# A change to a kernel

A Trainium2 kernel in Tile. Each change is traced through the code before it is run; then its result is given, and at the end why.

## The inputs

From the reference program:

~~~python
D_MODEL = 1024
BATCH = 1
SEQ = 512
DEPTH = 2
N_MIXERS = 2
D_PLE = 256
D_FF = 2816
RMS_EPS = 1e-6
SSD_EXPAND = 2
SSD_D_INNER = SSD_EXPAND * D_MODEL
SSD_HEAD_DIM = 64
SSD_HEADS = SSD_D_INNER // SSD_HEAD_DIM
SSD_GROUPS = 8
SSD_D_STATE = 128
SSD_CONV = 5
SSD_CHUNK = 128
SSD_BC = SSD_GROUPS * SSD_D_STATE
SSD_CONV_DIM = SSD_D_INNER + 4 * SSD_BC
SSD_IN_DIM = SSD_D_INNER + SSD_CONV_DIM + 2 * SSD_HEADS
GRID_W = 64
NA_HEAD_DIM = 64
NA_HEADS = D_MODEL // NA_HEAD_DIM
NA_WIN_ROWS = 8
NA_WIN_COLS = 16
NA_QBLOCK_COLS = 16
NA_KBLOCK_COLS = NA_QBLOCK_COLS + NA_WIN_COLS
NA_RPB_ROWS = 2 * NA_WIN_ROWS - 1
NA_RPB_COLS = 2 * NA_WIN_COLS - 1
N_SSD_LAYERS = (DEPTH + 1) // 2
N_NA_LAYERS = DEPTH // 2
kernel_name = "bidir_hybrid_ssd_natten_macaron"
~~~

The reference program's inputs, by name, type and shape:

~~~text
x: float32 [1, 512, 1024]
p: float32 [2, 1, 512, 256]
ffn1_norm: float32 [2, 1024]
ffn1_w_gu: float32 [2, 1024, 5632]
ffn1_w_down: float32 [2, 2816, 1024]
mix_norm: float32 [2, 1024]
ffn2_norm: float32 [2, 1024]
ffn2_w_gu: float32 [2, 1024, 5632]
ffn2_w_down: float32 [2, 2816, 1024]
ple_norm: float32 [2, 1024]
ple_w_gate: float32 [2, 1024, 1024]
ple_w_proj: float32 [2, 256, 1024]
ple_post_norm: float32 [2, 1024]
ssd_w_in: float32 [1, 1024, 8256]
ssd_conv_w: float32 [1, 5, 6144]
ssd_conv_b: float32 [1, 6144]
ssd_dt_bias: float32 [1, 2, 32]
ssd_a_log: float32 [1, 2, 32]
ssd_d: float32 [1, 32]
ssd_norm: float32 [1, 2048]
ssd_w_out: float32 [1, 2048, 1024]
na_w_qkv: float32 [1, 1024, 3072]
na_q_norm: float32 [1, 64]
na_k_norm: float32 [1, 64]
na_rpb: float32 [1, 16, 15, 31]
na_w_out: float32 [1, 1024, 1024]
~~~

## The kernel

This version passes the check below. Parts that the changes do not touch are left out, as marked.

~~~python
from contextlib import ExitStack
import concourse.bass as bass
import concourse.tile as tile
from concourse import mybir
from concourse._compat import with_exitstack
F32 = mybir.dt.float32
F32R = mybir.dt.float32r
I32 = mybir.dt.int32
AF = mybir.ActivationFunctionType
ALU = mybir.AluOpType
AX = mybir.AxisListType
P = 128
T = 512
D = 1024
KD = D // P
DEPTH = 2
FF = 2816
NF = FF // P
FIRST = ((0, 6), (6, 10), (10, 14), (14, 18), (18, 22))
OTHERS = ((0, 4), (4, 8), (8, 12), (12, 16), (16, 22))
HT = T // 2
EPS = 1e-6
NH = 32
NG = 8
NC = T // P
NEG = -1.0e30
SCRATCH = 1024
FILL = 12288 - 10016
C_G1, C_GM, C_G2, C_GP, C_GQ = 0, 16, 32, 48, 64
C_SN = 80
C_D = 96
C_CW = 112
C_CB = 352
C_DTB, C_NQ, C_NK = 400, 401, 402
C_N = 403
M_LE, M_GE, M_GT, M_LT, M_ID, M_BLK, M_SEL = 0, 128, 256, 384, 512, 640, 768
M_N = 896
KC0 = (0, 8, 24, 32)
VAR = (0, 1, 1, 2)
TURN = (0, 3, 1, 5, 2, 4, 6)
# ... lines 41 to 57 left out
def trunk(ctx, tc, A, out):
    nc = tc.nc
    v, s, g, te, sy = nc.vector, nc.scalar, nc.gpsimd, nc.tensor, nc.sync
    cp = ctx.enter_context(tc.tile_pool(name="cp", bufs=1))
    sp = ctx.enter_context(tc.tile_pool(name="sp", bufs=12))
    fp = ctx.enter_context(tc.tile_pool(name="fp", bufs=1))
    v.memset(fp.tile([P, FILL // 4], F32, name="fill")[:, :1], 0.0)
    wp = ctx.enter_context(tc.tile_pool(name="wp", bufs=4))
    bp = ctx.enter_context(tc.tile_pool(name="bp", bufs=1))
    ps = ctx.enter_context(tc.tile_pool(name="ps", bufs=2, space=bass.MemoryType.PSUM))
    dp = ctx.enter_context(tc.tile_pool(name="dp", bufs=1, space=bass.MemoryType.DRAM))
    uid = [0]
    def nm(t):
        uid[0] += 1
        return f"{t}{uid[0]}"
    def sm(shape, dt=F32):
        return sp.tile([P] + list(shape), dt, name=nm("sm"), tag="sm", bufs=12)
    def slot(tag, bufs):
        return lambda dt=F32: bp.tile([P, T], dt, name=nm(tag), tag=tag, bufs=bufs)
    hs, t2, sc, sq = slot("hs", 8), slot("t2", 7), slot("sc", 15), slot("sq", 4)
    def md(dt=F32):
        return bp.tile([P, 2, T], dt, name=nm("md"), tag="md", bufs=24)
    def xa(dt=F32R):
        return md(dt)
    def rt(dt=F32):
        return bp.tile([P, T], dt, name=nm("rt"), tag="rt", bufs=3)
    def bank(tag, bufs):
        return ps.tile([P, T], F32, name=nm("ps"), tag=tag, bufs=bufs)
    mm_bank = lambda: bank("mm", 5)
    px_bank = lambda: bank("px", 3)
    cst = cp.tile([P, C_N], F32, name="cst")
    h = [hs() for _ in range(KD)]
    msk = cp.tile([P, M_N], F32, name="msk")
    ones_d = cp.tile([P, P], F32, name="ones_d")
    v.memset(ones_d, 1.0 / D)
    mean = {}
    for scale in (1.0, 4.0, 0.5):
        mean[scale] = cp.tile([P, P], F32R, name=f"mean{len(mean)}")
        s.mul(out=mean[scale], in_=ones_d, mul=scale)
    idle = ps.tile([P, T], F32, name="idle", tag="px", bufs=3)
    for _ in range(14):
        te.matmul(out=idle[:, :P], lhsT=ones_d, rhs=ones_d, start=True, stop=True)
    warm = cp.tile([P, 1], F32, name="warm")
    ident = msk[:, M_ID:M_ID + P]
    def col(i):
        return cst[:, i:i + 1]
    def park(k):
        hd = dp.tile([P, T], F32, name=nm("hd"))
        sy.dma_start(out=hd, in_=h[k])
        h[k] = None
        return hd
    def fetch(k, hd):
        h[k] = hs()
        sy.dma_start(out=h[k], in_=hd)
# ... lines 112 to 119 left out
                def ahead(p, i_):
                    if i_ == 0:
                        yield "g", [gw[p - plain // 2, x, y] for x, y in ((1, 0), (0, 0), (1, 1), (0, 1))]
                    yield "s", (p, i_)
# ... lines 124 to 161 left out
    def load_unit():
        src, tag = loads.pop(0)
        raw = wp.tile([P, 1024], F32, name=nm("wr"), tag="wr", bufs=4) if tag == "wr" else wide()
        n = src.shape[-1]
        sy.dma_start(out=raw[:, :n], in_=src)
        raws.append((raw, n, tag))
        waiting[tag] += 1
    def take():
        if not raws:
            load_unit()
        raw, n, tag = raws.pop(0)
        waiting[tag] -= 1
        return raw, n
    def top_up():
        while loads and waiting[loads[0][1]] < {"wr": 3, "md": 2}[loads[0][1]]:
            load_unit()
    def split_raw(raw, n):
        hi = wp.tile([P, 1024], F32R, name=nm("wh"), tag="wh", bufs=3)
        splits.append(s.copy(out=hi[:, :n], in_=raw[:, :n]))
        lo = wp.tile([P, 1024], F32R, name=nm("wl"), tag="wl", bufs=3)
        v.tensor_sub(out=lo[:, :n], in0=raw[:, :n], in1=hi[:, :n])
        ready.append((hi, lo))
    def wide():
        return md().rearrange("p a b -> p (a b)")
# ... lines 186 to 213 left out
    def unit(last=False):
        while (not last or not ready) and len(ready) < 3 and prep_next():
            pass
        return ready.pop(0)
    def ahead(norm):
        with tc.issue_after(norm.ss.last.ins):
            for _ in range(4):
                prep_next()
    def part(xp, x, cols):
        return xp[x][:, cols] if isinstance(xp, tuple) else xp[:, x, cols]
    def gemm(pt, w, pairs, first=True, last=True, off=0, cols=slice(0, T), behind=False):
        hi, lo = w
        n = len(pairs)
        for k, xp in enumerate(pairs):
            sl = slice((off + k) * P, (off + k + 1) * P)
            m = te.matmul(out=pt, lhsT=hi[:, sl], rhs=part(xp, 0, cols), start=first and k == 0, stop=False)
            if behind and k == 0:
                tc.keep_in_program_order(m)
            te.matmul(out=pt, lhsT=hi[:, sl], rhs=part(xp, 1, cols), start=False, stop=False)
            gemm.last = te.matmul(out=pt, lhsT=lo[:, sl], rhs=part(xp, 0, cols), start=False,
                                  stop=last and k == n - 1)
# ... lines 235 to 252 left out
    def split(dst, src, gain):
        if gain is None:
            cast = s.copy(out=dst[:, 0, :], in_=src)
            split.low = v.tensor_sub(out=dst[:, 1, :], in0=src, in1=dst[:, 0, :])
        else:
            cast = s.activation(out=dst[:, 0, :], in_=src, func=AF.Copy, scale=gain)
            split.low = v.scalar_tensor_tensor(out=dst[:, 1, :], in0=src, scalar=gain, in1=dst[:, 0, :],
                                               op0=ALU.mult, op1=ALU.subtract)
        return cast
    def newton_rsqrt(m, y, a):
        v.tensor_scalar(out=y.bitcast(I32), in0=m.bitcast(I32), scalar1=1, scalar2=None, op0=ALU.arith_shift_right)
        v.tensor_scalar(out=y.bitcast(I32), in0=y.bitcast(I32), scalar1=-1, scalar2=0x5F3759DF,
                        op0=ALU.mult, op1=ALU.add)
        for _ in range(3):
            v.tensor_mul(out=a, in0=y, in1=y)
            v.scalar_tensor_tensor(out=a, in0=a, scalar=-0.5, in1=m, op0=ALU.mult, op1=ALU.mult)
            last = v.scalar_tensor_tensor(out=y, in0=a, scalar=1.5, in1=y, op0=ALU.add, op1=ALU.mult)
        return last
    def seeded_rsqrt(m, y, a):
        s.activation(out=y, in_=m, func=AF.Ln)
        s.activation(out=y, in_=y, func=AF.Exp, scale=-0.5)
        s.activation(out=a, in_=y, func=AF.Square)
        v.scalar_tensor_tensor(out=a, in0=a, scalar=-0.5, in1=m, op0=ALU.mult, op1=ALU.mult)
        v.scalar_tensor_tensor(out=y, in0=a, scalar=1.5, in1=y, op0=ALU.add, op1=ALU.mult)
    class SumSq:
        def __init__(self):
            self.acc = None
        def add(self, src, fast=False):
            q = sq()
            s.activation(out=q, in_=src, func=AF.Square)
            if self.acc is None:
                self.acc = q
            else:
                (v if fast else g).tensor_add(out=self.acc, in0=self.acc, in1=q)
        def begin(self, scale=1.0, eps=EPS, behind=None):
            self.scale, self.hi, self.lo = scale, sq(F32R), rt(F32R)
            cast = s.copy(out=self.hi, in_=self.acc)
            with tc.issue_after((behind or cast).ins):
                s.preload_act_table_set("natural_log_exp_and_others")
            self.last = v.scalar_tensor_tensor(out=self.lo, in0=self.acc, scalar=eps * D / (scale * P), in1=self.hi,
                                               op0=ALU.add, op1=ALU.subtract)
        def spread(self, follows=None):
# ... lines 295 to 301 left out
            if follows is not None:
                with tc.issue_after(square.ins):
                    s.preload_act_table(follows)
            v.scalar_tensor_tensor(out=a, in0=a, scalar=-0.5, in1=pt, op0=ALU.mult, op1=ALU.mult)
            v.scalar_tensor_tensor(out=y, in0=a, scalar=1.5, in1=y, op0=ALU.add, op1=ALU.mult)
            self.y = y
        def end(self):
            return self.y
    class Norm:
        def __init__(self, gain, alloc=xa):
            self.gain = gain
            self.alloc = alloc
            self.ss = SumSq()
            self.pairs = []
        def prep(self, k, count=True):
            pr = self.alloc()
            self.last_cast = split(pr, h[k], col(self.gain + k))
            self.pairs.append(pr)
            if count:
                self.count(k)
        def count(self, k, fast=False):
            self.ss.add(h[k], fast=fast or k == KD - 1)
        def begin(self, half=False):
            if half:
                self.ss.begin(4.0, 4.0 * EPS)
            else:
                self.ss.begin()
        def spread(self, follows):
            self.ss.spread(follows)
        def end(self):
            return self.ss.end()
    def ffn(norm, nxt, between=None, first=None, at=4):
        R = [None]
        mids = {}
        held = []
        def mid():
            norm.begin()
            ahead(norm)
# ... lines 340 to 373 left out
        def activate(f, pg, pu):
            gm = t2()
            v.tensor_mul(out=gm, in0=pg, in1=R[0])
            s.activation(out=gm, in_=gm, func=AF.Silu)
            um = t2()
            v.tensor_mul(out=um, in0=pu, in1=R[0])
            v.tensor_mul(out=um, in0=um, in1=gm)
            m = md(F32R)
            split(m, um, None)
            mids[f] = m
        xs = [[None] * 4 for _ in range(7)]
        spare = []
        def sc_r():
            return bp.tile([P, T], F32R, name=nm("sc"), tag="sc", bufs=15)
# ... lines 388 to 407 left out
            def room():
                if kk < 3:
                    return sc_r(), sc_r()
                m = md(F32R)
                return m[:, 0, :], m[:, 1, :]
# ... lines 413 to 447 left out
            def whole(to, more=False):
                for j in range(2):
                    o = to[:, j * HT:(j + 1) * HT]
                    if more:
                        v.tensor_add(out=o, in0=pt[j][:, HT:], in1=o)
                    else:
                        s.copy(out=o, in_=pt[j][:, HT:])
                    v.tensor_add(out=o, in0=pt[j][:, :HT], in1=o)
# ... lines 456 to 478 left out
        def halve(hl, x, c):
            x = x.rearrange("p (j t) -> p j t", j=2)
            s.copy(out=hl[0][:, :, c], in_=x)
            v.tensor_sub(out=hl[1][:, :, c], in0=x, in1=hl[0][:, :, c])
# ... lines 483 to 538 left out
        def finish():
            r3 = ss.end()
            for n in range(KD):
                pp[n] = (pp[n], r3)
        yield pp, (lambda: ss.begin(4.0, 4.0 * EPS)), ss.spread, finish
    def ple(l, norm, pp, nxt):
        halves = (slice(0, T // 2), slice(T // 2, T))
        def gate(n, pt, R, cs):
            if isinstance(pp[n], tuple):
                p_, r3 = pp[n]
                tc.keep_in_program_order(
                    v.scalar_tensor_tensor(out=p_, in0=p_, scalar=col(C_GQ + 8 * l + n), in1=r3, op0=ALU.mult,
                                           op1=ALU.mult))
                pp[n] = p_
            u = t2()[:, cs]
            v.tensor_mul(out=u, in0=pt, in1=R[:, cs])
            s.activation(out=u, in_=u, func=AF.Tanh)
            v.scalar_tensor_tensor(out=u, in0=u, scalar=1.0, in1=pp[n][:, cs], op0=ALU.add, op1=ALU.mult)
            v.tensor_add(out=h[n][:, cs], in0=h[n][:, cs], in1=u)
        R = None
        for n in range(KD):
# ... lines 560 to 578 left out
            if n == 1:
                R = norm.end()
# ... lines 581 to 585 left out
    def ssd(norm, nxt):
        ccw = cp.tile([P, 288], F32, name="ccw")
        v.tensor_scalar(out=ccw, in0=cst[:, C_CW:C_CW + 288], scalar1=0.5, scalar2=None, op0=ALU.mult)
        ea = cp.tile([P, 64], F32, name="ea")
        sy.dma_start(out=ea, in_=A["alog"].to_broadcast([P, 64]))
        ones_t = cp.tile([P, P], F32, name="ones_t")
# ... lines 592 to 601 left out
        R = norm.end()
# ... lines 603 to 607 left out
        cdec = cp.tile([P, 3, 2, 32], F32, name="cdec")
        crow = dp.tile([2, NH, T], F32, name="crow")
        vrow = dp.tile([2, NH, T], F32, name="vrow")
# ... lines 611 to 665 left out
            def lines(to, x):
                for c in range(NC):
                    sy.dma_start(out=to[:, :, cs(c)].rearrange("d h t -> h d t"),
                                 in_=rowt[c * 32:(c + 1) * 32, x:x + 256].rearrange("h (d t) -> h d t", d=2))
# ... lines 670 to 673 left out
        ydram = dp.tile([16, P, T], F32, name="ydram")
        ss = SumSq()
        def conv(src, ct, dst):
            a = t2()
            w = lambda j: ccw[:, j * 48 + ct:j * 48 + ct + 1]
            conv.tap = s.activation(out=a, in_=src, func=AF.Identity, scale=w(2), bias=ccw[:, 240 + ct:241 + ct])
            for j in (0, 1, 3, 4):
                o = j - 2
# ... lines 682 to 684 left out
            th = t2()
            with tc.issue_after(steps.log.ins):
                conv.tanh = s.activation(out=th, in_=a, func=AF.Tanh)
            v.scalar_tensor_tensor(out=dst, in0=th, scalar=1.0, in1=a, op0=ALU.add, op1=ALU.mult)
        def project(gi):
            bt, ct_, xt, zt = md(), md(), md(), md()
            cts = (16 + gi, 32 + gi, 24 + gi, 40 + gi, 2 * gi, 2 * gi + 1)
            dsts = (bt[:, 0], bt[:, 1], ct_[:, 0], ct_[:, 1], xt[:, 0], xt[:, 1])
            due = []
            for i in range(8):
                raw = gi == 0 and i < 3
                if gi == 0 and i == 0:
                    pt = pt0
                else:
                    pt, w = mm_bank(), unit()
                    c = 6 if gi == 0 and i == 6 else KD
                    gemm(pt, w, (norm.pairs if raw else xn)[:c], last=c == KD)
                    if c < KD:
                        with tc.issue_after(gemm.last.ins):
                            next(sizes)
                        gemm(pt, w, xn[c:], first=False, off=c)
                if gi > 1 and i == 0:
                    yield
                if i < 6:
                    if raw:
                        xb = t2()
                        v.tensor_mul(out=xb, in0=pt, in1=R)
                        pt = xb
                    due.append((pt, cts[i], dsts[i]))
                while len(due) > (2 if gi == 0 and i < 5 else 0):
                    conv(*due.pop(0))
                if i > 5:
                    th = t2()
                    s.activation(out=th, in_=pt, func=AF.Tanh, scale=0.5)
                    v.scalar_tensor_tensor(out=zt[:, i - 6, :], in0=th, scalar=1.0, in1=pt, op0=ALU.add, op1=ALU.mult)
                yield bt, ct_, xt, zt
        def bc4(ap):
            return ap.unsqueeze(2).to_broadcast([P, 4, 64])
        def f4(ap):
            return ap.rearrange("p (a b) -> p a b", a=4)
        cs = lambda c: slice(c * P, (c + 1) * P)
        def expo(gi, j):
            hd, dr = 4 * gi + j // 2, j % 2
            cb = hs()
            sy.dma_start(out=cb, in_=crow[dr, hd:hd + 1, :].to_broadcast([P, T]))
            e = sc()
            for c in range(NC):
                s.activation(out=e[:, cs(c)], in_=cb[:, cs(c)], func=AF.Relu, scale=-1.0,
                             bias=cum[:, dr, c, hd:hd + 1])
            for c in range(NC):
                s.activation(out=e[:, cs(c)], in_=e[:, cs(c)], func=AF.Exp, scale=-1.0,
                             bias=dtk[:, c, 64 + dr * 32 + hd:65 + dr * 32 + hd])
            return e
        def spaced(j):
            with tc.issue_after(conv.tap.ins):
                return expo(0, j)
        def scan(gi, bt, ct_, xt, zt, e0):
            h0 = 4 * gi
            es = list(e0)
            def need(n):
                while len(es) <= min(7, n + (gi == 0)):
                    es.append(spaced(len(es)) if gi == 0 else expo(gi, len(es)))
            def masked(j):
                g.tensor_mul(out=es[j], in0=es[j], in1=cbm[j % 2])
                if j % 2:
                    g.tensor_add(out=es[j - 1], in0=es[j - 1], in1=es[j])
            tok = []
            for c in range(NC):
                pt = px_bank() if c % 2 == 0 else mm_bank()
                srcs = [xt[:, 0], xt[:, 1]] + [bt[:, dr] for dr in range(2) if c != 3 - 3 * dr]
                w_ = P * len(srcs)
                for i, src in enumerate(srcs):
                    te.transpose(out=pt[:, cs(i)], in_=src[:, cs(c)], identity=ident)
                if c % 2 == 0:
                    tk = md()
                copied[:] = [s.copy(out=tk[:, c % 2, :w_], in_=pt[:, :w_])]
                tok.append(tk[:, c % 2, :])
            if gi == NG - 1:
                yield
            cbm = []
            for dr in range(2):
                pt = (mm_bank if gi and dr == 0 else px_bank)()
                for c in range(NC):
                    te.matmul(out=pt[:, cs(c)], lhsT=bt[:, dr, cs(c)], rhs=ct_[:, dr, cs(c)], start=True, stop=True)
                m = sc()
                mk = (M_LE, M_GE)[dr]
                v.tensor_mul(out=m.rearrange("p (c q) -> p c q", c=NC), in0=pt.rearrange("p (c q) -> p c q", c=NC),
                             in1=msk[:, mk:mk + P].unsqueeze(1).to_broadcast([P, NC, P]))
                cbm.append(m)
            need(1)
            yield
            xds = []
            for st in range(3):
                xd = sc()
                for dr in range(2):
                    c = st if dr == 0 else 3 - st
                    dl = slice(dr * 256, (dr + 1) * 256)
                    g.tensor_mul(out=f4(xd[:, dl]), in0=f4(tok[c][:, :256]), in1=bc4(dte[:, dr, c, h0:h0 + 4]))
                xds.append(xd)
            masked(0)
            masked(1)
            need(2)
            masked(2)
            yield
            final = gi == NG - 1
            need(3)
            masked(3)
            if final:
                need(4)
                masked(4)
            yield
            prev = []
            for st in range(3):
                if st % 2 == 0:
                    pv = md()
                dst = pv[:, st % 2, :]
                xd = xds[st]
                pt = px_bank()
                for dr in range(2):
                    c = st if dr == 0 else 3 - st
                    dl = slice(dr * 256, (dr + 1) * 256)
                    te.matmul(out=pt[:, dl], lhsT=tok[c][:, 256 + P * (st and dr):384 + P * (st and dr)], rhs=xd[:, dl],
                              start=True, stop=True)
                if st == 0:
                    s.copy(out=dst, in_=pt)
                else:
                    for dr in range(2):
                        dl = slice(dr * 256, (dr + 1) * 256)
                        v.tensor_mul(out=f4(dst[:, dl]), in0=f4(prev[-1][:, dl]), in1=bc4(cdec[:, st, dr, h0:h0 + 4]))
                    v.tensor_add(out=dst, in0=dst, in1=pt)
                prev.append(dst)
            for j in (5, 6) if final else (4,):
                need(j)
                masked(j)
            yield
            def within(j):
                pd = px_bank()
                for c in range(NC):
                    for hh in range(2):
                        o = (2 * j + hh) * 64
                        te.matmul(out=pd[hh * 64:(hh + 1) * 64, cs(c)], lhsT=tok[c][:, o:o + 64],
                                  rhs=es[4 * j + 2 * hh][:, cs(c)], start=c == 0, stop=c == NC - 1)
                y = sc()
                v.scalar_tensor_tensor(out=y, in0=xt[:, j, :], scalar=col(C_D + 2 * gi + j), in1=pd,
                                       op0=ALU.mult, op1=ALU.add)
                return y
            def across(j):
                res = []
                for dr in range(2):
                    po = (px_bank, mm_bank)[dr]()
                    vb = hs()
                    for hh in range(2):
                        hd = h0 + 2 * j + hh
                        sy.dma_start(out=vb[hh * 64:(hh + 1) * 64, :],
                                     in_=vrow[dr, hd:hd + 1, :].to_broadcast([64, T]))
                    cc = (1, 2, 3) if dr == 0 else (0, 1, 2)
                    for c in cc:
                        st = c - 1 if dr == 0 else 2 - c
                        o = dr * 256 + j * P
                        te.matmul(out=po[:, cs(c)], lhsT=prev[st][:, o:o + P], rhs=ct_[:, dr, cs(c)],
                                  start=True, stop=True)
                    rg = slice(cc[0] * P, (cc[-1] + 1) * P)
                    v.tensor_mul(out=vb[:, rg], in0=po[:, rg], in1=vb[:, rg])
                    res.append((rg, vb))
                return res
            def gated(j, y, parts):
                for rg, vb in parts:
                    g.tensor_add(out=y[:, rg], in0=y[:, rg], in1=vb[:, rg])
                def finish():
                    v.tensor_mul(out=y, in0=y, in1=zt[:, j, :])
                    ss.add(y)
                    if gi == NG - 1:
                        late.append(y)
                    else:
                        sy.dma_start(out=ydram[2 * gi + j], in_=y)
                if gi == NG - 1:
                    finish()
                else:
                    pending.append(finish)
            if final:
                y = within(0)
                need(7)
                masked(7)
                yield
                gated(0, y, across(0))
                parts = across(1)
                yield
                gated(1, within(1), parts)
                yield
                return
            need(5)
            masked(5)
            yield
            need(6)
            masked(6)
            yield
            need(7)
            masked(7)
            parts = [across(j) for j in range(2)]
            yield
            ys = [within(j) for j in range(2)]
            for j in range(2):
                gated(j, ys[j], parts[j])
            yield
        late, pending = [], []
        rows = {}
        def row(k, pr):
            if k in rows:
                return rows.pop(k)
            yt = pr[:, 1, :].bitcast(F32)
            sy.dma_start(out=yt, in_=ydram[k])
            return yt
        def early_rows():
            for k in range(6):
                rows[k] = t2()
                sy.dma_start(out=rows[k], in_=ydram[k])
            for k in (6, 7):
                held_[k] = md(F32R)
                rows[k] = row(k, held_[k])
        def later_rows():
            for k in range(8, 14):
                rows[k] = t2()
                sy.dma_start(out=rows[k], in_=ydram[k])
        held_, row_cast, casts = {}, [], {}
        copied = []
        def pairs_of(ks):
            res = []
            for k in ks:
                pr = held_.pop(k) if k in held_ else md(F32R)
                yt = row(k, pr) if k < 14 else late[k - 14]
                cast = casts[k] = split(pr, yt, col(C_SN + k))
                if k < 6:
                    row_cast[:] = [cast, split.low]
                res.append(pr)
            return res
        parts = []
        def out_half():
            two = [(mm_bank(), unit()) for _ in range(2)]
            for d in range(KD):
                if d < 2:
                    for k in range(4 * d, 4 * d + 4):
                        for pt, w in two:
                            gemm(pt, w, prs[k:k + 1], first=k == 0, last=k == 7, off=k)
                    done_ = [pt for pt, _ in two] if d else []
                else:
                    done_ = [mm_bank()]
                    gemm(done_[0], unit(), prs)
                for pt in done_:
                    if len(parts) % 2 == 0:
                        m = md()
                    s.copy(out=m[:, len(parts) % 2, :], in_=pt)
                    parts.append(m[:, len(parts) % 2, :])
                yield
        sizes = steps()
        for i, cur in enumerate(project(0)):
            if i == 1:
                next(sizes)
        e0 = [expo(0, 0)]
        next(sizes)
        def count(gi, i):
            if gi == NG - 1:
                return 1
            if gi:
                return int(0 < i < 7)
            return (0, 0, 1, 1, 1, 1, 2, 1)[i]
        before = None
        for gi in range(NG):
            beside = project(gi + 1) if gi + 1 < NG else out_half()
            sn = scan(gi, *cur, e0)
            if gi == NG - 1:
                prs = pairs_of(range(2))
                next(before)
                next(sn)
                prs += pairs_of(range(2, 8))
            if gi:
                if gi < NG - 1:
                    next(beside)
                    next(before)
                next(sn)
            for i, r in enumerate(beside):
                cur = r
                while pending:
                    with tc.issue_after((row_cast if gi == NG - 1 else copied)[0].ins):
                        if gi == NG - 1:
                            with tc.issue_after(row_cast[1].ins):
                                pending.pop(0)()
                        else:
                            pending.pop(0)()
                if gi == 0 and i == 1:
                    e0.append(spaced(1))
                for _ in range(count(gi, i)):
                    next(sn, None)
                if i == 1 and gi == NG - 1:
                    later_rows()
                if i == 5 and gi == NG - 2:
                    early_rows()
                if i == 6 and gi + 1 < NG:
                    e0 = [expo(gi + 1, 0)]
            before = sn
        prs = pairs_of(range(8, 16))
        ss.begin(0.5, 4.0 * EPS, casts[15])
        for d in range(KD):
            pt, w = mm_bank(), unit(d == KD - 1)
            gemm(pt, w, prs[:1], last=False)
            if d == 0:
                ss.spread()
                r2 = ss.end()
            old = sc()
            sy.dma_start(out=old, in_=hd[d])
            gemm(pt, w, prs[1:], first=False, off=1)
            h[d] = hs()
            u = t2()
            grid = "p (r c) -> p r c"
            by_column = h[d].rearrange("p (c r) -> p r c", c=64)
            if d < KD - 1:
                v.tensor_add(out=u, in0=pt, in1=parts[d])
                v.tensor_mul(out=u, in0=u, in1=r2)
                v.tensor_add(out=by_column, in0=old.rearrange(grid, c=64), in1=u.rearrange(grid, c=64))
            else:
                v.tensor_mul(out=u, in0=parts[d], in1=r2)
                v.tensor_add(out=by_column, in0=old.rearrange(grid, c=64), in1=u.rearrange(grid, c=64))
                w = t2()
                v.tensor_mul(out=w.rearrange("p (c r) -> p r c", c=64), in0=pt.rearrange(grid, c=64),
                             in1=r2.rearrange(grid, c=64))
                v.tensor_add(out=h[d], in0=h[d], in1=w)
            nxt(d)
    def attention(norm, nxt):
        hd = [park(k) for k in range(KD)]
        gqk = cp.tile([P, 1], F32, name="gqk")
        v.scalar_tensor_tensor(out=gqk, in0=col(C_NQ), scalar=0.125, in1=col(C_NK), op0=ALU.mult, op1=ALU.mult)
        kz, stacked = [], {}
        R = None
        sel_ = sc(F32R)
        sel = sel_[:, :P]
        s.copy(out=sel, in_=msk[:, M_SEL:M_SEL + P])
        def stack(src, a):
            kt = md(F32R)
            for x in range(2):
                sy.dma_start(out=kt[x * 64:(x + 1) * 64].bitcast(F32), in_=src[a * 64:(a + 1) * 64])
            return kt
        unlaid = []
        def lay(j, kn):
            if j < 2:
                stacked[j] = [stack(kn.bitcast(F32), a) for a in range(2)]
            else:
                kz[j] = dp.tile([P, 2, T], F32, name=nm("kd"))
                sy.dma_start(out=kz[j], in_=kn.bitcast(F32))
        def keys(js):
            nonlocal R
            raw, sq_, wait = [], [], []
            for j in js:
                if j == 7:
                    yield
                if j == 0:
                    pts = [mm_bank(), mm_bank()]
                    side_by_side(pts, norm.pairs, norm.begin, 7)
                    wait += enumerate(pts)
                if j < 2:
                    continue
                pt = mm_bank()
                if j == 2:
                    w = unit()
                    norm.spread(None)
                    R = norm.end()
                    gemm(pt, w, norm.pairs)
                else:
                    gemm(pt, unit(), norm.pairs)
                if j == 4:
                    yield
                wait.append((j, pt))
                while wait:
                    i, p = wait.pop(0)
                    if i % 2 == 0:
                        kt = md()
                    kj = kt[:, i % 2, :]
                    v.tensor_mul(out=kj, in0=p, in1=R)
                    q, qh, ql = t2(), sc(F32R), sc(F32R)
                    s.activation(out=q, in_=kj, func=AF.Square)
                    s.copy(out=qh, in_=q)
                    g.tensor_sub(out=ql, in0=q, in1=qh)
                    sq_ += [(i, qh), (i, ql)]
                    raw.append(kj)
            yield
            kst = px_bank()
            with tc.issue_after(gemm.last.ins):
                for n, (j, q) in enumerate(sq_):
                    o = 16 * j + 2 * js[0]
                    te.matmul(out=kst[:8], lhsT=sel[:, o:o + 8], rhs=q, start=n == 0, stop=n == 7)
                m, rk, ra = sc(), sc(), sc()
                v.tensor_scalar(out=m[:8], in0=kst[:8], scalar1=EPS, scalar2=None, op0=ALU.add)
            yield
            seeded_rsqrt(m[:8], rk[:8], ra[:8])
            rkd = dp.tile([8, T], F32, name=nm("rkd"))
            sy.dma_start(out=rkd, in_=rk[:8])
            yield
            for i in range(4):
                rb = sc()
                for a in range(2):
                    r_ = slice(a * 64, (a + 1) * 64)
                    sy.dma_start(out=rb[r_], in_=rkd[2 * i + a:2 * i + a + 1, :].to_broadcast([64, T]))
                if js[0]:
                    yield
                v.scalar_tensor_tensor(out=rb, in0=raw[i], scalar=gqk, in1=rb, op0=ALU.mult, op1=ALU.mult)
                kn = md(F32R)
                split(kn, rb, None)
                j = js[0] + i
                kz.append(None)
                if j == 0 or j > 3:
                    lay(j, kn)
                else:
                    unlaid.append((j, kn))
                if js[0]:
                    yield
            yield
        made = {}
        def half_gemm(pt, w, half):
            gemm(pt, w, norm.pairs[4 * half:4 * half + 4], first=half == 0, last=half == 1, off=4 * half,
                 behind=True)
        def project(j):
            bt, bu = md().rearrange("p x (y k) -> p (x y) k", y=2), sq().rearrange("p (x k) -> p x k", x=2)
            sy.dma_start(out=bt, in_=A["bias"][j, :, :4, :])
            sy.dma_start(out=bu, in_=A["bias"][j, :, 4:, :])
            bias = [[(bt[:, n] if n < 4 else bu[:, n - 4]) for n in range(3 * a, 3 * a + 3)] for a in range(2)]
            pt, w = mm_bank(), unit()
            half_gemm(pt, w, 0)
            yield
            half_gemm(pt, w, 1)
            qb = t2()
            v.tensor_mul(out=qb, in0=pt, in1=R)
            qq = sc()
            s.activation(out=qq, in_=qb, func=AF.Square)
            qs = [bp.tile([P, T], F32R, name=nm("hs"), tag="hs", bufs=8) for _ in range(2)]
            s.copy(out=qs[0], in_=qb)
            v.tensor_sub(out=qs[1], in0=qb, in1=qs[0])
            qk = []
            for a in range(2):
                r_ = slice(a * 64, (a + 1) * 64)
                qt = bp.tile([P, T], F32R, name=nm("hs"), tag="hs", bufs=8)
                for x in range(2):
                    c_ = slice(x * 64, (x + 1) * 64)
                    sy.dma_start(out=qt[c_].bitcast(F32), in_=qs[x][r_].bitcast(F32))
                qk.append((qt, stacked.get(j, [None] * 2)[a] or stack(kz[j], a)))
            while unlaid:
                lay(*unlaid.pop(0))
            yield
            pt, w = mm_bank(), unit()
            half_gemm(pt, w, 0)
            pq = px_bank()
            for b in range(4):
                te.matmul(out=pq[:, 2 * b:2 * b + 2], lhsT=qq[:, b * P:(b + 1) * P], rhs=msk[:, M_BLK:M_BLK + P:64],
                          start=True, stop=True)
            mq, rq = sm([8]), sm([8])
            v.tensor_scalar(out=mq, in0=pq[:, :8], scalar1=EPS, scalar2=None, op0=ALU.add)
            newton_rsqrt(mq, rq, sm([8]))
            yield
            half_gemm(pt, w, 1)
            vt = t2()
            v.tensor_mul(out=vt, in0=pt, in1=R)
            made[j] = (bias, qk, rq, vt)
            yield
        opr = [None] * 8
        def attend(j):
            bias, qk, rq, vt = made.pop(j)
            st, pT = {}, {}
            def scores(bs):
                pscore = [px_bank() for _ in range(2)]
                for n, b in enumerate(bs):
                    for (qt, kt), p in zip(qk, pscore):
                        for y in range(2):
                            te.matmul(out=p[:, n * 256:(n + 1) * 256], lhsT=qt[:, b * P:(b + 1) * P],
                                      rhs=kt[:, y, KC0[b] * 8:KC0[b] * 8 + 256], start=y == 0 and n == 0,
                                      stop=y == 1 and n == 1)
                for n, b in enumerate(bs):
                    soften(b, [p[:, n * 256:(n + 1) * 256] for p in pscore])
            def soften(b, pscore):
                x = st[b] = sc()
                for a in range(2):
                    sl = slice(a * 256, (a + 1) * 256)
                    v.scalar_tensor_tensor(out=x[:, sl], in0=pscore[a], scalar=rq[:, 2 * b + a:2 * b + a + 1],
                                           in1=bias[a][VAR[b]], op0=ALU.mult, op1=ALU.add)
                mx, su = sm([2]), sm([2])
                v.tensor_reduce(out=mx, in_=x.rearrange("p (a k) -> p a k", a=2), axis=AX.X, op=ALU.max)
                v.tensor_scalar(out=mx, in0=mx, scalar1=-1.0, scalar2=None, op0=ALU.mult)
                for a in range(2):
                    sl = slice(a * 256, (a + 1) * 256)
                    s.activation(out=x[:, sl], in_=x[:, sl], func=AF.Exp, bias=mx[:, a:a + 1],
                                 accum_out=su[:, a:a + 1])
                v.reciprocal(out=su, in_=su)
                for a in range(2):
                    sl = slice(a * 256, (a + 1) * 256)
                    if a:
                        v.tensor_scalar(out=x[:, sl], in0=x[:, sl], scalar1=su[:, a:a + 1], scalar2=None, op0=ALU.mult)
                    else:
                        s.activation(out=x[:, sl], in_=x[:, sl], func=AF.Copy, scale=su[:, a:a + 1])
            vk_ = md()
            def values(half):
                pv = px_bank()
                for i in range(4):
                    b, u = 2 * half + i // 2, i % 2
                    k0 = KC0[b] * 8 + u * P
                    te.transpose(out=pv[:, i * P:(i + 1) * P], in_=vt[:, k0:k0 + P], identity=ident)
                s.copy(out=vk_[:, half, :], in_=pv)
            vk = vk_.rearrange("p x (i d) -> p (x i) d", d=P)
            def turn(b):
                pp = (px_bank, mm_bank)[b % 2]()
                x = st.pop(b)
                for i in range(4):
                    te.transpose(out=pp[:, i * P:(i + 1) * P], in_=x[:, i * P:(i + 1) * P], identity=ident)
                y = pT[b] = sc()
                s.copy(out=y, in_=pp)
            def weigh(po):
                for b in range(3, -1, -1):
                    y = pT.pop(b)
                    for u in range(2):
                        for a in range(2):
                            i = 2 * a + u
                            te.matmul(out=po[a * 64:(a + 1) * 64, b * P:(b + 1) * P],
                                      lhsT=vk[:, 2 * b + u, a * 64:(a + 1) * 64], rhs=y[:, i * P:(i + 1) * P],
                                      start=b == 3 and u == 0, stop=b == 0 and u == 1)
# ... lines 1204 to 1219 left out
        def out_start():
            for d in range(4):
                pt, w = mm_bank(), unit()
                gemm(pt, w, opr[:3], last=False, behind=True)
                yield
                gemm(pt, w, opr[3:6], first=False, last=False, off=3, behind=True)
                outs.append((pt, w))
                yield
# ... lines 1228 to 1261 left out
    begun = [(loads.pop(0)[0], wp.tile([P, 1024], F32, name=nm("wr"), tag="wr", bufs=4)) +
# ... lines 1263 to 1267 left out
    def half(x):
        return slice(512 * x, 512 * x + 512)
    def bring(u, x):
        sy.dma_start(out=begun[u][1][:, half(x)], in_=begun[u][0][:, half(x)])
    def cut(u, x):
        src, raw, hi, lo = begun[u]
        cast = s.copy(out=hi[:, half(x)], in_=raw[:, half(x)])
        v.tensor_sub(out=lo[:, half(x)], in0=raw[:, half(x)], in1=hi[:, half(x)])
        return cast
# ... lines 1277 to 1290 left out
    def first(pts, pairs):
# ... lines 1292 to 1303 left out
        prep_next()
        with tc.issue_after(splits[-1].ins):
            for k in range(KD):
                n.count(k, True)
# ... lines 1308 to 1323 left out
def prepare(inp):
    import numpy as np
    def units(w):
        k, n = w.shape[0] // P, w.shape[1] // P
        return w.reshape(k, P, n, P).transpose(2, 1, 0, 3).reshape(n, P, k * P)
# ... lines 1329 to 1348 left out
    order = [64]
    for gi in range(NG):
        order += [32 + gi, 48 + gi, 40 + gi, 56 + gi, 16 + 2 * gi, 17 + 2 * gi, 2 * gi, 2 * gi + 1]
    o["w_in"] = wi[order]
# ... lines 1353 to 1399 left out
def kernel(**inputs):
# ... lines 1401 to 1405 left out
    A = {k[3:-5]: nc.dram_tensor(k, a.shape, mybir.dt.from_np(a.dtype), kind="ExternalInput").ap()
         for k, a in arrays.items()}
    out = nc.dram_tensor("out_0_dram", (P, KD, T), F32, kind="ExternalOutput").ap()
    with tile.TileContext(nc) as tc:
        trunk(tc, A, out)
    r = run_bass_kernel_spmd(nc, [arrays], core_ids=[0])
# ... lines 1412 to 1414 left out
~~~

## The check

Each version is built for the chip and then run in the instruction-level simulator with its race detector on. The run must end, and the outputs must be finite and agree with the reference within bounds. A version can fail by a data race, a semaphore race, a deadlock, NaN or inf, wrong values, a read of memory that it has not written, or a refusal by the build. The simulator fills memory that was never written with NaN and refuses most reads of bytes that still belong to an earlier tile. Tile gives a tile its slot at its first write; tiles of one tag take their slots in the order in which the code first writes them, while other ready work may be reordered; a deadlock over slots is found when the kernel is built.

## Change 1, to the kernel above

~~~diff
--- before.py
+++ after.py
@@ -956,6 +956,7 @@
                 next(before)
                 next(sn)
                 prs += pairs_of(range(2, 8))
+                later_rows()
             if gi:
                 if gi < NG - 1:
                     next(beside)
@@ -974,8 +975,6 @@
                     e0.append(spaced(1))
                 for _ in range(count(gi, i)):
                     next(sn, None)
-                if i == 1 and gi == NG - 1:
-                    later_rows()
                 if i == 5 and gi == NG - 2:
                     early_rows()
                 if i == 6 and gi + 1 < NG:
~~~

### Trace

1. The diff, in order.
   - Hunk 1 adds `later_rows()` after `prs += pairs_of(range(2, 8))`, under `gi == NG - 1` and before the `beside` loop. It touches six `t2` tiles (tag `t2`, 7 slots), sync DMAs, and the DRAM tile `ydram[8..13]`.
   - Hunk 2 removes the call that ran at `i == 1 and gi == NG - 1`. Tiles, shapes and indices are unchanged; only the place in program order moves.

2. Slots of `t2`. `early_rows()` runs at gi=6, i=5 and fills `rows[0..5]`, six slots. The conv work of `project(7)` is over by its i=5. Its i=6 and i=7 take one `th = t2()` each, in the seventh slot or one freed by an earlier reader. At gi=7, `pairs_of(range(2))` and `pairs_of(range(2, 8))` split rows 0 to 5, and those splits are the last readers. The six tiles of `later_rows()` therefore follow their releasers in the code. `out_half` and the final scan take no `t2`, so the order of first writes in the tag is the same as before. Does the earlier place create a slot cycle? The new DMAs need only splits already issued, and `later_rows()` takes no `md`. No cycle is seen here.

3. Who writes `ydram[8..13]`? Only `finish` inside `gated` does: `sy.dma_start(out=ydram[2 * gi + j], in_=y)`, for gi below 7. Rows 8 and 9 come from gi=4, 10 and 11 from gi=5, and 12 and 13 from gi=6. For every gi below 7, `finish` is not run at once: `pending.append(finish)`.

4. When does the gi=6 scan reach `gated`? The yields of a non-final scan are: after `need(1)` (1), after `masked(2)` (2), after `masked(3)` (3), after `masked(4)` (4), after `masked(5)` (5), after `masked(6)` (6), after `parts` (7), after the `gated` calls (8). In gi=6 the `if gi:` block gives one `next(sn)`. `count(6, i)` is 1 for i=1..6, which gives six more. The scan stops at yield 7, with `gated` not run. `before = sn` keeps it.

5. At gi=7 the order is `pairs_of(range(2))`, then `next(before)`, which runs segment 8: `within`, then `gated` for j=0 and 1. That puts two closures in `pending`. `next(sn)` starts the last scan, which stops at its first `yield` after the token copies. Then come `pairs_of(range(2, 8))` and the new `later_rows()`. The list `pending` still holds both closures.

6. When is `pending` emptied? Only in `while pending:` inside `for i, r in enumerate(beside)`, so at i=0 of gi=7. In the old order the i=0 pass issued the stores to `ydram[12]` and `ydram[13]`, and the i=1 pass read them. In the new order `for k in range(8, 14)` reads rows 12 and 13 first.

7. Rows 8 to 11 by the same test: the gi=4 closures were flushed at i=0 of gi=5 and the gi=5 closures at i=0 of gi=6. Both are ahead of the new call, so those four reads have a writer behind them.

8. Can the scheduler mend rows 12 and 13? Dependencies are recorded from access history as instructions are traced. With the read traced first, the later store becomes a write after read, and is held until the load has finished. The load can never receive the data. The order is enforced, so this is neither a race nor a wait cycle: the load waits for slots freed by the row splits, and the store waits for the load.

9. What do the bytes hold? `ydram` has `bufs=1` and one allocation, and no other line shown writes its rows 12 and 13. They are unwritten at that moment, NaN in the simulator. `rows[12]` and `rows[13]` then feed `split(pr, yt, col(C_SN + k))` in `pairs_of(range(8, 16))`, and from there every final matmul of the output projection. If the read itself went unremarked, NaN would reach `h[d]`.

10. The other neighbours. The six loads stand earlier on the sync queue, ahead of the two stores and some weight loads, which alters time only. The accumulation `ss.add(y)` stays in its closures, so the sum of squares is untouched. No PSUM bank or operand form changes.

11. Weighing. One fault is certain on every schedule: `later_rows()` loads `ydram[12]` and `ydram[13]` before the pending closures of gi=6 store them. The first event is a read of memory never written; NaN in the output would be only its consequence. The forecast is a failure by an unwritten read, with NaN as the nearest alternative label.

Verdict before the run: it reads memory that it has not written, or goes out of bounds (chance of passing: 2 in 100).

### Result

The version produced NaN or inf.

~~~text
NonfiniteError: ydram_3517 has 65536 nan elements, 100%
~~~

## Trying a fix

Steps 5, 6 and 9 found it: `ydram_3517` is the DRAM tile of `later_rows()`, and 65536 NaN elements, 100%, are one 128 by 512 row that `pending` has not stored. The repair must run both closures first; doing so here keeps all six loads early.

~~~diff
--- before.py
+++ after.py
@@ -957,4 +957,8 @@
                 next(sn)
                 prs += pairs_of(range(2, 8))
+                while pending:
+                    with tc.issue_after(row_cast[0].ins):
+                        with tc.issue_after(row_cast[1].ins):
+                            pending.pop(0)()
                 later_rows()
             if gi:
~~~

The stores of rows 12 and 13 are now traced before their loads, so each load waits for its store. `row_cast` already holds the k=5 split, as in the old flush, and the sum of squares keeps its order. The closures need no output-projection result, so the earlier store waits should close no cycle. The remaining risk is slot or queue order around weight loads in left-out lines; a pass is very likely. Chance of passing: 93 in 100.

The patched version passed the check.

The run confirms that both closures, traced before `later_rows()`, give rows 12 and 13 their stores and that no wait cycle follows; the patched version was not run on a chip. The patch cures the fault and keeps all six loads early. It gives up tracing those stores after the first step of `out_half`, and leaves the branch for `gi == NG - 1` in the loop's `while pending:` without work. No other printed place needs mending.

## Why change 1 failed

The rule comes from Tile's tracking: dependencies follow traced order, so a store traced after a load waits for it and cannot feed it. Before the change the loads at i=1 stood behind the flush at i=0, which protected them. A chip would be harmed too (not run): the loads would take whatever bytes DRAM held, and the output projection would use them.

The trace in hindsight. The forecast of a failure, and its cause, were right; the label was not, since step 11 and the verdict named an unwritten read and the check reported NaN, which step 11 held only as the nearest alternative. Steps 4 to 6 decided it and hold, and they rest on printed lines alone. Step 10 is false where it says that standing ahead of the two stores alters time only: that order is the fault itself. Step 9 says too much with "every final matmul": only the matmuls on the pairs of rows 12 and 13 read the NaN, though every output `d` sums them in. The run did not reach the `h[d]` effect of step 9. The failing run settles that no slot cycle was found at the build, the doubt in step 2. It does not test step 7; nor does the patched version's pass, since its `while pending:` empties the whole list before the loads, and that step rests on the printed lines. Step 2 also assumes that the left-out `prep_next`, which `unit()` calls, takes no `t2`; the pass fits that but does not prove it.

To carry over. When a DRAM reload is moved earlier in a kernel that queues its stores as closures, find where each closure is run, not where it is queued, and check that every row read has been flushed by then.
